# A change to a kernel

A Trainium2 kernel in Tile. Each change is traced through the code before it is run; then its result is given, and at the end why.

## The inputs

From the reference program:

~~~python
D_MODEL = 1024
BATCH = 1
SEQ = 256
DEPTH = 4
N_MIXERS = 3
MOBA_HEADS = 8
MOBA_HEAD_DIM = D_MODEL // MOBA_HEADS
MOBA_BLOCK = 256
MOBA_TOPK = 3
MOBA_Q_BLOCK = 64
SCONV_WIDTH = 3
GDN_HEADS = 8
GDN_HEAD_DIM = D_MODEL // GDN_HEADS
GDN_CONV_WIDTH = 4
GDN_CHUNK = 64
FFN_DIM = 2816
FFN_CONV_WIDTH = 3
NORM_EPS = 1e-6
NEG_INF = -1e30
N_MOBA = (DEPTH + 2) // 3
N_SCONV = (DEPTH + 1) // 3
N_GDN = DEPTH // 3
kernel_name = 'hybrid_moba_shortconv_gdn_convffn'
_drawn_inputs = setup_inputs
def setup_inputs(seed: int = 0) -> dict:
    key = jax.random.key(seed)
    ks = jax.random.split(key, 24)
    f32 = jnp.float32
    d = D_MODEL
    def dense(k, shape):
        return jax.random.normal(k, shape, f32) * (shape[-2] ** -0.5)
    def gain(k, shape):
        return 1.0 + 0.02 * jax.random.normal(k, shape, f32)
    def conv(k, shape):
        return jax.random.normal(k, shape, f32) * (shape[-2] ** -0.5)
    dt = jnp.exp(jax.random.uniform(ks[14], (N_GDN, GDN_HEADS), f32, math.log(1e-3), math.log(1e-1)))
    return {
        'x': jax.random.normal(ks[0], (BATCH, SEQ, d), f32),
        'mix_norm': gain(ks[1], (DEPTH, d)),
        'ffn_norm': gain(ks[2], (DEPTH, d)),
        'final_norm': gain(ks[3], (d,)),
        'moba_w_qkv': dense(ks[4], (N_MOBA, d, 3 * d)),
        'moba_w_o': dense(ks[5], (N_MOBA, d, d)),
        'sconv_w_in': dense(ks[6], (N_SCONV, d, 3 * d)),
        'sconv_conv': conv(ks[7], (N_SCONV, SCONV_WIDTH, d)),
        'sconv_w_out': dense(ks[8], (N_SCONV, d, d)),
        'gdn_w_in': dense(ks[9], (N_GDN, d, 4 * d + 2 * GDN_HEADS)),
        'gdn_conv': conv(ks[10], (N_GDN, GDN_CONV_WIDTH, 3 * d)),
        'gdn_a_log': jnp.log(jax.random.uniform(ks[11], (N_GDN, GDN_HEADS), f32, 1.0, 16.0)),
        'gdn_dt_bias': dt + jnp.log(-jnp.expm1(-dt)),
        'gdn_norm': gain(ks[12], (N_GDN, GDN_HEAD_DIM)),
        'gdn_w_o': dense(ks[13], (N_GDN, d, d)),
        'ffn_w_up': dense(ks[15], (DEPTH, d, 2 * FFN_DIM)),
        'ffn_conv': conv(ks[16], (DEPTH, FFN_CONV_WIDTH, 2 * FFN_DIM)),
        'ffn_w_down': dense(ks[17], (DEPTH, FFN_DIM, d)),
    }
def setup_inputs(seed=0):
    import zlib
    import numpy as np
    out = dict(_drawn_inputs(seed))
    spreads = {}
    factors = {}
    for name, (base, spread) in spreads.items():
        noise = np.random.default_rng([zlib.crc32(name.encode()), seed]).standard_normal(out[name].shape)
        drawn = base * np.exp(spread * noise) if base else spread * noise
        out[name] = jnp.asarray(drawn.astype(out[name].dtype))
    for name, factor in factors.items():
        out[name] = (out[name] * factor).astype(out[name].dtype)
    return out
~~~

## The kernel

This version passes the check below. Parts that the changes do not touch are left out, as marked.

~~~python
from contextlib import ExitStack
import numpy as np
import concourse.bass as bass
import concourse.tile as tile
from concourse import mybir
from concourse._compat import with_exitstack
F32 = mybir.dt.float32
F32R = mybir.dt.float32r
AF = mybir.ActivationFunctionType
ALU = mybir.AluOpType
PSUM = bass.MemoryType.PSUM
P = 128
D = 1024
T = 256
DEPTH = 4
KB = D // P
H = 8
FFN = 2816
FB = FFN // P
EPS = 1e-6
CH = 8
CW = CH * P
N_MOBA, N_SCONV, N_GDN = 2, 1, 1
G_H = 4
BLK = 16
NB = 6
GDN_FILL = "q0 q1 q2 q3 q4 q5 q6 q7 v0 z0 v1 v2 v3 z1 z2 z3"
PRIO = (1, 0)
WARM = 5
OUT = [slice(0, 1), slice(1, 3), slice(3, 5), slice(5, 7), slice(7, 8)]
TILE = 0.327
LAG = 1.75
L_HEAD, L_SOFTMAX, L_TURN, L_MIX, L_READY = 3.5, 9.0, 1.0, 2.5, 0.5
L_QK, L_V, L_LEN, L_SYS, L_BLOCKS, L_JOIN, L_XI, L_PM, L_OUT = 6.0, 6.0, 1.0, 0.5, 6.0, 13.0, 1.0, 2.5, 1.0
PV_MIX = 0
PV_FFN = PV_MIX + DEPTH * KB
PV_FIN = PV_FFN + DEPTH * KB
PV_SC = PV_FIN + KB
PV_GC = PV_SC + 3 * KB
PV_FC = PV_GC + 4 * 3 * KB
PV_GN = PV_FC + DEPTH * 3 * 2 * FB
PV_N = PV_GN + 1
C_ID = 0
C_ONE = C_ID + P
C_BASE = C_ONE + P
C_TRI = C_BASE + 3 * P
C_NEG = C_TRI + P
C_BD = C_NEG + P
C_LV = C_BD + P
C_UP = C_LV + P
C_EO = C_UP + P
C_ST = C_EO + 2
C_N = C_ST + 2 * H
def constants():
# ... lines 55 to 71 left out
    return c
def plan(n_k, *cuts):
    return [(g, ks) for groups, cut in cuts for ks in (range(cut), range(cut, n_k)) for g in groups if ks]
PAIRS = [(n, n + 1) for n in range(0, KB, 2)]
PLAN_ALL = plan(KB, (PAIRS, KB))
PLAN_HALVES = plan(KB, (PAIRS, KB // 2))
PLAN_DOWN = plan(FB, (PAIRS[:2], FB - 5), (PAIRS[2:3], FB), ([(KB - 2,), (KB - 1,)], FB))
QK_GROUPS = [(0, 1)] + [(h,) for h in range(2, H)]
class Stream:
    RAW, AHEAD, FINE = 4, 5, 4
    def __init__(self, nc, pool, dram, n):
        self.nc, self.pool, self.dram, self.n = nc, pool, dram, n
        self.raw, self.parts = {}, {}
        self.loaded = self.split = self.piece = 0
        self.at = 0
        self.later = []
    def pieces(self, c):
        n = 2 if c < self.FINE else 1
        return [slice(i * CW // n, (i + 1) * CW // n) for i in range(n)]
    def load_piece(self):
        c = self.loaded
        if c < self.n:
            if self.piece == 0:
                self.raw[c] = self.pool.tile([P, CW], F32, name="wraw", bufs=self.RAW)
# ... lines 96 to 103 left out
    def load(self):
        c = self.loaded
        while self.loaded == c and c < self.n:
            self.load_piece()
    def convert(self):
        c = self.split
        if c < self.n:
# ... lines 111 to 113 left out
            hi = self.pool.tile([P, CW], F32R, name="whi", bufs=self.AHEAD + 1)
            lo = self.pool.tile([P, CW], F32R, name="wlo", bufs=self.AHEAD + 1)
# ... lines 116 to 120 left out
            self.load()
    def take(self, n=1):
        c, o = divmod(self.at, CH)
        if o == 0:
            self.parts.pop(c - 1, None)
            while self.split < min(self.n, c + self.AHEAD):
                self.convert()
        self.at += n
        hi, lo = self.parts[c]
        s = slice(o * P, (o + n) * P)
        return hi[:, s], lo[:, s]
class Weave:
    def __init__(self):
        self.t, self.done, self.steps = 0.0, {}, []
    def set(self, name, lag=0.0):
        self.done[name] = self.t + lag
    def add(self, step):
        self.steps.append([self.t, step])
    def due(self, at):
        return max((self.done.get(n, 1e9) for n in at), default=self.t) if isinstance(at, tuple) else at
    def pump(self):
        while True:
            step = next((s for s in self.steps if self.due(s[0]) <= self.t), None)
            if step is None:
                return
            try:
                cost, wait = next(step[1])
                self.t += cost
                step[0] = wait if isinstance(wait, tuple) else self.t + wait
            except StopIteration:
                self.steps.remove(step)
    def until(self, at):
        while self.due(at) > self.t:
            self.t = min([self.due(at)] + [self.due(s[0]) for s in self.steps])
            assert self.t < 1e9, (at, [s[0] for s in self.steps])
            self.pump()
    def run(self, fill):
        for f in fill:
            if isinstance(f, tuple):
                self.until(f)
            else:
                self.t += f
            self.pump()
        while self.steps:
            self.until(min(self.due(s[0]) for s in self.steps))
            self.pump()
@with_exitstack
def trunk(ctx: ExitStack, tc: tile.TileContext, xT, wstream, pvec, cst, wba, hv, out):
    nc = tc.nc
    V, S, G = nc.vector, nc.scalar, nc.gpsimd
    keep = ctx.enter_context(tc.tile_pool(name="keep", bufs=1))
    wpool = ctx.enter_context(tc.tile_pool(name="wpool", bufs=1))
    psum = ctx.enter_context(tc.tile_pool(name="psum", bufs=1, space=PSUM))
    tmp = ctx.enter_context(tc.tile_pool(name="tmp", bufs=2))
    x = keep.tile([P, KB, T], F32, name="x")
    xht = keep.tile([P, KB, T], F32R, name="xh")
    xlt = keep.tile([P, KB, T], F32R, name="xl")
    xh, xl = [[z[:, k, :] for k in range(KB)] for z in (xht, xlt)]
    pv = keep.tile([P, PV_N], F32, name="pv")
    cs = keep.tile([P, C_N], F32, name="cs")
    xg = []
    half8 = keep.tile([P, 2, 8], F32, name="half8")
    V.memset(half8[:, 0], -0.5)
    V.memset(half8[:, 1], 0.5)
    warm = keep.tile([P, 8], F32, name="warm")
    S.activation(warm, half8[:, 0], AF.Square)
    ws = Stream(nc, wpool, wstream, wstream.shape[0])
    nc.sync.dma_start(out=pv[:, :PV_SC], in_=pvec[:, :PV_SC])
    for k in range(KB):
        nc.sync.dma_start(out=x[:, k], in_=xT[:, k])
        ws.load_piece()
    nc.sync.dma_start(out=cs[:, :C_TRI], in_=cst[:, :C_TRI])
    ws.later = [(pv[:, PV_SC:], pvec[:, PV_SC:]), (cs[:, C_TRI:], cst[:, C_TRI:])]
    class Tensor:
        last = None
        def matmul(self, *a, **k):
            self.last = nc.tensor.matmul(*a, **k)
        def transpose(self, *a, **k):
            self.last = nc.tensor.transpose(*a, **k)
    PE = Tensor()
    idle = keep.tile([P, T], F32, name="idle")
    V.memset(idle, 0.0)
    for _ in range(WARM):
        PE.matmul(psum.tile([P, 512], F32, name="sm", bufs=4)[:, :T], lhsT=idle[:, :P], rhs=idle,
                  start=True, stop=True)
    def after(inst):
        tc.add_manual_dep(inst.ins, PE.last.ins.name, mybir.DependencyInfo(
            mybir.DependencyClass.NoSync, mybir.DependencyReason.SCHED_ONLY), reason="a DMA's latency")
# ... lines 209 to 211 left out
    def bank(tag, bufs=4):
        return psum.tile([P, 512], F32, name=tag, bufs=bufs)
    def col(c):
        return pv[:, c:c + 1]
    sums = []
    def feed(n, gain, square=True):
        xn = x[:, n, :]
        if gain is not None:
            S.activation(xh[n], xn, AF.Copy, scale=col(gain + n))
            V.scalar_tensor_tensor(xl[n], xn, col(gain + n), xh[n].bitcast(F32),
                                   op0=ALU.mult, op1=ALU.subtract)
        if square:
            squares(n, KB - 1 if gain is None else KB)
        if gain is None:
            S.activation(xg[0][:, n, :], xn, AF.Copy, scale=col(PV_FIN + n))
    def squares(n, apart=KB):
        if n == 0:
            sums.clear()
        sq = tmp.tile([P, T], F32, name="sq", bufs=5)
        S.activation(sq, x[:, n, :], AF.Square)
        if 0 < n < apart:
            G.tensor_add(sums[0], sums[0], sq)
        else:
            sums.append(sq)
    wv = Weave()
    ctx.enter_context(tc.manual_schedule(engines={mybir.EngineType.PE}))
    class Norm:
        def steps(self, copy=True):
            wv.done.pop("norm", None)
            if not sums:
                for n in range(KB):
                    squares(n)
            ps = bank("sm")
            for i, sq in enumerate(sums):
                for j in range(2):
                    PE.matmul(ps[:, j:j + 1], lhsT=sq[:, j * P:(j + 1) * P], rhs=ones[:, 0:1],
                              start=(i == 0 and j == 0), stop=(i == len(sums) - 1), skip_group_check=True)
            ms = tmp.tile([P, 2], F32, name="ms")
            V.tensor_scalar(ms, ps[:, 0:2], 1.0 / D, EPS, op0=ALU.mult, op1=ALU.add)
            self.rt = tmp.tile([P, 2], F32, name="rt")
            G.tensor_tensor(self.rt, ms, half8[:, 0, 0:2], op=ALU.pow)
            yield 0.3, 1.5 * LAG
            pb = bank("sm")
            for j in range(2):
                PE.matmul(pb[:, j * P:(j + 1) * P], lhsT=self.rt[:, j:j + 1].to_broadcast([P, P]), rhs=ident,
                          start=True, stop=True)
            self.rb = pb[:, :T]
            if copy:
                self.rb = tmp.tile([P, T], F32, name="rb")
                S.copy(self.rb, pb[:, :T])
            self.rb2 = self.rb.unsqueeze(1).to_broadcast([P, 2, T])
            wv.set("norm")
            yield 0.45, 0
    def product(ps, n, rh, rl):
        for k in range(n):
            wh, wl = ws.take()
            PE.matmul(ps, lhsT=wh, rhs=rh[k], start=(k == 0), stop=False, skip_group_check=True)
            PE.matmul(ps, lhsT=wh, rhs=rl[k], start=False, stop=False, skip_group_check=True)
            PE.matmul(ps, lhsT=wl, rhs=rh[k], start=False, stop=(k == n - 1), skip_group_check=True)
            yield TILE
    def products(pss, ks, n, rh, rl, width=2):
        for k in ks:
            for ps in pss:
                for g in range(width):
                    wh, wl = ws.take()
                    po = ps[:, g * T:(g + 1) * T]
                    first, last = k == 0 and g == 0, k == n - 1
                    PE.matmul(po, lhsT=wh, rhs=rh[k], start=first, stop=False, skip_group_check=True)
                    PE.matmul(po, lhsT=wh, rhs=rl[k], start=False, stop=False, skip_group_check=True)
                    PE.matmul(po, lhsT=wl, rhs=rh[k], start=False, stop=last, skip_group_check=True)
                yield width * TILE
    def pairs(z):
        return z.rearrange("p (g t) -> p g t", g=2)
    def residual(n_k, rh, rl, gain, order, needs=None):
        pss = {}
        for blocks, ks in order:
            n, w = blocks[0], len(blocks)
            if needs:
                yield needs[ks.start]
            if ks.start == 0:
                pss[n] = bank("mm")
            yield from products([pss[n]], ks, n_k, rh, rl, w)
            if ks.stop == n_k:
                xn = x[:, n:n + w, :]
                V.tensor_add(xn, xn, pss.pop(n)[:, :w * T].rearrange("p (g t) -> p g t", g=w))
                for n in blocks:
                    feed(n, gain)
    def split(dst_h, dst_l, src):
        S.copy(dst_h, src)
        V.tensor_sub(dst_l, src, dst_h.bitcast(F32))
    def conv(y, u, taps):
        S.activation(y, u, AF.Copy, scale=col(taps[0]))
        for d, c in enumerate(taps[1:], 1):
            V.scalar_tensor_tensor(y[:, d:], u[:, :T - d], col(c), y[:, d:], op0=ALU.mult, op1=ALU.add)
    def ffn(l, gain):
        base = PV_FC + l * 3 * 2 * FB
        nm = Norm()
        with tc.tile_pool(name=f"ffn{l}", bufs=1) as pool:
            ah = pool.tile([P, FB, T], F32R, name="ah")
            al = pool.tile([P, FB, T], F32R, name="al")
            def gate(j, ps):
                yield 0, ("norm",)
                u = pool.tile([P, 2, T], F32, name="u", bufs=2)
                V.tensor_mul(u, pairs(ps), nm.rb2)
                y = pool.tile([P, 2, T], F32, name="y", bufs=2)
                for g in range(2):
                    conv(y[:, g, :], u[:, g, :],
                         [base + k * 2 * FB + g * FB + j for k in (2, 1, 0)])
                S.activation(y[:, 0, :], y[:, 0, :], AF.Silu)
                a = pool.tile([P, T], F32, name="a", bufs=2)
                V.tensor_mul(a, y[:, 0, :], y[:, 1, :])
                split(ah[:, j, :], al[:, j, :], a)
            def fill():
                for j in range(FB):
                    ps = bank("mm")
                    yield from products([ps], range(KB), KB, xh, xl)
                    if j == 0:
                        wv.add(nm.steps())
                    wv.add(gate(j, ps))
                yield from residual(FB, [ah[:, j, :] for j in range(FB)], [al[:, j, :] for j in range(FB)],
                                    gain, PLAN_DOWN)
            wv.run(fill())
    def moba(gain):
        scale = P ** -0.5
        nm = Norm()
        with tc.tile_pool(name="moba", bufs=1) as pool:
            rq = pool.tile([P, 2, T], F32, name="rq")
            pT = pool.tile([P, H, 3, P], F32, name="pT")
            v = pool.tile([P, 2, D], F32, name="v")
            oh = pool.tile([P, H, T], F32R, name="oh")
            ol = pool.tile([P, H, T], F32R, name="ol")
            rows = (slice(0, P), slice(P, 3 * P))
            def head(h, ps):
                yield 0, ("norm",)
                if h == 0:
                    V.tensor_scalar(rq[:, 0, :], nm.rb, -scale, None, op0=ALU.mult)
                    V.tensor_copy(rq[:, 1, :], nm.rb)
                qk = pool.tile([P, 2, T], F32, name="qk", bufs=2)
                V.tensor_mul(qk, pairs(ps), rq)
                nb = pool.tile([P, 3 * P], F32, name="nb", bufs=2)
                S.mul(nb, cs[:, C_BASE:C_BASE + 3 * P], 2.0 ** -(h + 1))
                yield 0, L_HEAD
                sc = bank("sm")
                PE.matmul(sc[:, :P], lhsT=qk[:, 0, :P], rhs=qk[:, 1, :P], start=True, stop=True)
                PE.matmul(sc[:, P:3 * P], lhsT=qk[:, 0, P:], rhs=qk[:, 1, :], start=True, stop=True)
                p = pool.tile([P, 3 * P], F32, name="p", bufs=2)
                st = pool.tile([P, 6], F32, name="st", bufs=2)
                for i, s in enumerate(rows):
                    V.tensor_tensor_reduce(out=p[:, s], in0=sc[:, s], in1=nb[:, s], scale=1.0, scalar=3e38,
                                           op0=ALU.add, op1=ALU.min, accum_out=st[:, i:i + 1])
                    S.activation(p[:, s], p[:, s], AF.Exp, bias=st[:, i:i + 1], scale=-1.0,
                                 accum_out=st[:, 2 + i:3 + i])
                V.reciprocal(st[:, 4:6], st[:, 2:4])
                for i, s in enumerate(rows):
                    V.tensor_scalar(p[:, s], p[:, s], st[:, 4 + i:5 + i], None, op0=ALU.mult)
                yield 0.65, L_SOFTMAX
                pt = bank("sm")
                for i in range(3):
                    PE.transpose(pt[:, i * P:(i + 1) * P], p[:, i * P:(i + 1) * P], ident)
                S.copy(pT[:, h].rearrange("p a b -> p (a b)"), pt[:, :3 * P])
                wv.set(f"p{h}", L_TURN)
                yield 0.16, 0
            def mix(half, pss):
                for t in range(2):
                    S.activation(v[:, t, half * 512:(half + 1) * 512], pss[t], AF.Copy, scale=nm.rt[:, t:t + 1])
                yield 0, L_MIX
                for h in range(4 * half, 4 * half + 4):
                    yield 0, (f"p{h}",)
                    po = bank("sm")
                    hs = slice(h * P, (h + 1) * P)
                    PE.matmul(po[:, :T], lhsT=v[:, 0, hs], rhs=pT[:, h, 0:2, :], start=True, stop=False)
                    PE.matmul(po[:, P:T], lhsT=v[:, 1, hs], rhs=pT[:, h, 2, :], start=False, stop=True)
                    split(oh[:, h, :], ol[:, h, :], po[:, :T])
                    yield 0.65, 0
                wv.set(f"o{half}", L_READY)
            def fill():
                for n in list(wv.done):
                    if n != "norm":
                        wv.done.pop(n)
                for hs in QK_GROUPS:
                    pss = [bank("mm") for _ in hs]
                    yield from products(pss, range(KB), KB, xh, xl)
                    if hs[0] == 0:
                        wv.add(nm.steps())
                    for h, ps in zip(hs, pss):
                        wv.add(head(h, ps))
                for half in range(2):
                    pss = [bank("mm") for _ in range(2)]
                    for k in range(KB):
                        wh, wl = ws.take(4)
                        for t in range(2):
                            th, tl = xh[k][:, t * P:(t + 1) * P], xl[k][:, t * P:(t + 1) * P]
                            PE.matmul(pss[t], lhsT=th, rhs=wh, start=(k == 0), stop=False)
                            PE.matmul(pss[t], lhsT=tl, rhs=wh, start=False, stop=False)
                            PE.matmul(pss[t], lhsT=th, rhs=wl, start=False, stop=(k == KB - 1))
                        yield 4 * TILE
                    wv.add(mix(half, pss))
                yield from residual(H, [oh[:, h, :] for h in range(H)], [ol[:, h, :] for h in range(H)], gain,
                                    PLAN_HALVES, {0: ("o0",), KB // 2: ("o1",)})
            wv.run(fill())
    def sconv(gain):
        nm = Norm()
        with tc.tile_pool(name="sconv", bufs=1) as pool:
            r2 = pool.tile([P, T], F32, name="r2")
            yh = pool.tile([P, KB, T], F32R, name="yh")
            yl = pool.tile([P, KB, T], F32R, name="yl")
            def gate(j, pcx, pb):
                yield 0, ("norm",)
                if j == 0:
                    V.tensor_mul(r2, nm.rb, nm.rb)
                c = pool.tile([P, T], F32, name="c", bufs=2)
                V.tensor_mul(c, pcx[:, :T], r2)
                V.tensor_mul(c, c, pcx[:, T:])
                y = pool.tile([P, T], F32, name="y", bufs=2)
                conv(y, c, [PV_SC + k * KB + j for k in (2, 1, 0)])
                V.tensor_mul(y, y, nm.rb)
                V.tensor_mul(y, y, pb[:, :T])
                split(yh[:, j, :], yl[:, j, :], y)
            def fill():
                for j in range(KB):
                    pcx, pb = bank("mm"), bank("mm")
                    yield from products([pcx], range(KB), KB, xh, xl)
                    if j == 0:
                        wv.add(nm.steps())
                    yield from product(pb[:, :T], KB, xh, xl)
                    wv.add(gate(j, pcx, pb))
                yield from residual(KB, [yh[:, j, :] for j in range(KB)], [yl[:, j, :] for j in range(KB)], gain,
                                    PLAN_ALL)
            wv.run(fill())
    def gdn(gain):
        nm = Norm()
        NS = 2 * G_H
        with tc.tile_pool(name="gdn", bufs=1) as pool, \
                tc.tile_pool(name="gdn_dram", bufs=2, space=bass.MemoryType.DRAM) as dram:
            wb = pool.tile([P, KB, 2 * H], F32, name="wb")
            hp = pool.tile([P, 2 * H], F32, name="hp")
            nc.sync.dma_start(out=wb, in_=wba)
            nc.sync.dma_start(out=hp, in_=hv)
            ws2 = pool.tile([P, KB, 4 * H], F32R, name="ws2")
            S.copy(ws2[:, :, :2 * H], wb)
            V.tensor_sub(ws2[:, :, 2 * H:], wb, ws2[:, :, :2 * H].bitcast(F32))
            bt = pool.tile([P, 2, H], F32, name="bt")
            g = pool.tile([P, 2, H], F32, name="g")
            gc = pool.tile([P, 3, H], F32, name="gc")
            dl = pool.tile([P, H], F32, name="dl")
            eg = pool.tile([P, H], F32, name="eg")
            neg = pool.tile([P, H], F32, name="neg")
            yh, yl = {}, {}
            def big(dt=F32):
                return pool.tile([P, NS, P], dt, name="big", bufs=NB)
            def taps(q, h):
                return [PV_GC + k * 3 * KB + q * KB + h for k in (3, 2, 1, 0)]
            def gates():
                e = pool.tile([P, 2, H], F32, name="e")
                ea = pool.tile([P, H], F32, name="ea")
                pg = bank("sm")
                for k in range(KB):
                    PE.matmul(pg[:4 * H, :T], lhsT=ws2[:, k, :], rhs=xh[k], start=(k == 0), stop=False)
                    PE.matmul(pg[:4 * H, :T], lhsT=ws2[:, k, :], rhs=xl[k], start=False, stop=(k == KB - 1))
                yield 1.75, ("norm",)
                gs = pool.tile([4 * H, T], F32, name="gs")
                S.copy(gs, pg[:4 * H, :T])
                yield 0, LAG
                pba = bank("sm")
                for t in range(2):
                    PE.matmul(pba[:, t * 16:(t + 1) * 16], lhsT=gs[:, t * P:(t + 1) * P],
                              rhs=cs[:4 * H, C_ST:C_ST + 2 * H], start=True, stop=True)
                for t in range(2):
                    V.tensor_scalar(bt[:, t, :], pba[:, t * 16:t * 16 + H], nm.rt[:, t:t + 1], None, op0=ALU.mult)
                    V.scalar_tensor_tensor(g[:, t, :], pba[:, t * 16 + H:t * 16 + 16], nm.rt[:, t:t + 1], hp[:, H:],
                                           op0=ALU.mult, op1=ALU.add)
# ... lines 483 to 487 left out
                S.activation(e, e, AF.Ln, bias=1.0)
                V.tensor_scalar(bt, bt, 1.0, None, op0=ALU.add)
                V.reciprocal(bt, bt)
                V.scalar_tensor_tensor(g, g, 0.0, e, op0=ALU.max, op1=ALU.add)
                V.scalar_tensor_tensor(g, g, -1.0, ea.unsqueeze(1).to_broadcast([P, 2, H]),
                                       op0=ALU.mult, op1=ALU.mult)
                yield 0, 5 * LAG
                pg = bank("sm")
                PE.matmul(pg[:, 0:2 * H], lhsT=tri, rhs=g.rearrange("p a b -> p (a b)"), start=True, stop=False,
                          skip_group_check=True)
                PE.matmul(pg[:, 2 * H:3 * H], lhsT=ones, rhs=g[:, 0, :], start=False, stop=True,
                          skip_group_check=True)
                V.tensor_copy(gc.rearrange("p a b -> p (a b)"), pg[:, :3 * H])
                V.tensor_sub(dl, gc[:, 2, :], gc[:, 0, :])
                S.activation(dl, dl, AF.Exp)
                S.activation(eg, gc[:, 1, :], AF.Exp)
                V.tensor_scalar(neg, eg, -1.0, None, op0=ALU.mult)
                wv.set("gates")
                yield 0.1, LAG
                for s in halves:
                    yield from decays(s)
            class Half:
                def __init__(self, h0):
                    self.h0, self.y = h0, []
            def decays(s):
                s.dt = big().rearrange("p (a t) i -> p a t i", t=2)
                for a2 in range(0, G_H, 2):
                    pd = bank("sm")
                    for q in range(4):
                        h, t = s.h0 + a2 + q // 2, q % 2
# ... lines 518 to 527 left out
            def queries_keys(h, ps):
                yield 0, ("norm",)
                u = pool.tile([P, 2, T], F32, name="u", bufs=4)
                V.tensor_mul(u, pairs(ps), nm.rb2)
                y = pool.tile([P, 2, T], F32, name="yqk", bufs=H)
                for q in range(2):
                    conv(y[:, q, :], u[:, q, :], taps(q, h))
                yield 0, (f"d{G_H}",)
                S.activation(y, y, AF.Silu)
                halves[h // G_H].y.append(y)
                wv.set(f"q{h}", L_QK)
            def lengths(s):
                s.kt = pool.tile([P, G_H, P], F32, name="kt", bufs=2)
                s.rn = pool.tile([P, 2, NS], F32, name="rn", bufs=2)
                sj = pool.tile([P, 2, NS], F32, name="sj", bufs=2)
                sw = pool.tile([P, G_H], F32, name="sw", bufs=2)
                sm = pool.tile([P, 2, NS], F32, name="sums", bufs=2)
                for a in range(G_H):
                    yield 0, (f"q{s.h0 + a}",)
                    pt = bank("sm")
                    for i in range(4):
                        q, t = divmod(i, 2)
                        PE.transpose(pt[:, i * P:(i + 1) * P], s.y[a][:, q, t * P:(t + 1) * P], ident)
                    S.copy(s.kt[:, a, :], pt[:, 2 * P:3 * P])
                    for i in range(4):
                        q, t = divmod(i, 2)
                        m = 2 * a + t
                        jk = pool.tile([P, P], F32, name="jk", bufs=1)
# ... lines 556 to 558 left out
                V.tensor_scalar(sj[:, 0, :], sm[:, 0, :], EPS, float(P), op0=ALU.add, op1=ALU.mult)
                V.tensor_scalar(sj[:, 1, :], sm[:, 1, :], EPS, None, op0=ALU.add)
                for q in (1, 0):
                    G.tensor_tensor(s.rn[:, q, :], sj[:, q, :], half8[:, q, :], op=ALU.pow)
                s.sk = pool.tile([P, NS], F32, name="sk", bufs=2)
# ... lines 564 to 569 left out
            def systems(s):
                s.aq = pool.tile([P, NS, 2, P], F32, name="aq", bufs=2)
                yield 0, (f"d{s.h0}",)
                for a in range(G_H):
                    y = s.y[a]
                    pk = bank("sm")
                    for t in range(2):
                        ts = slice(t * P, (t + 1) * P)
# ... lines 578 to 587 left out
                d1 = dram.tile([NS * row], F32, name="d1")
# ... lines 589 to 595 left out
            def invert(s):
                nb, d1 = P // BLK, s.d1
                bl = pool.tile([NS * nb, BLK, BLK], F32, name="bl", bufs=1)
# ... lines 599 to 602 left out
                xb = pool.tile([NS * nb, BLK, BLK], F32, name="xb", bufs=1)
                xm = pool.tile([NS * nb, BLK, BLK], F32, name="xm", bufs=1)
# ... lines 605 to 613 left out
                d2 = dram.tile([NS, nb, BLK, BLK], F32, name="d2")
                nc.sync.dma_start(out=d2.rearrange("m b j i -> (m b) j i"), in_=xb)
                xc = pool.tile([P, NS, BLK], F32, name="xc", bufs=1)
                with nc.allow_non_contiguous_dma(reason="16 values of a block's row"):
                    nc.sync.dma_start(out=xc, in_=d2.rearrange("m b j i -> (b j) m i"))
                s.xt32 = pool.tile([P, NS, 2, BLK], F32, name="xt32", bufs=2)
# ... lines 620 to 622 left out
            def turn(s):
                s.xi32 = pool.tile([P, NS, 2 * BLK], F32, name="xi32", bufs=2)
                V.transpose(s.xi32.rearrange("p m i -> p (m i)"), s.xt32.rearrange("p m e i -> p (m e i)"))
            def join16(s):
# ... lines 627 to 648 left out
                s.xt, s.xi = big(), pool.tile([P // 2, NS, P // 2], F32, name="xi", bufs=2)
# ... lines 650 to 658 left out
            def join_half(s, n, starts, lower, xi, xt):
# ... lines 660 to 666 left out
                pm = pool.tile([P, NS, n], F32, name="m4", bufs=6)
                for b in starts:
                    dn = slice(b + n, b + 2 * n)
                    S.mul(pm[dn], wide(pp[dn, :NS * n]), -1.0)
                yield 0.7 * len(starts) * n / 32, LAG
                for b in starts:
                    up, dn = slice(b, b + n), slice(b + n, b + 2 * n)
# ... lines 674 to 676 left out
                    if b in lower:
                        pz = bank("sm")
                        for m in range(NS):
                            PE.matmul(cols(pz[dn], m), lhsT=xt(dn, m), rhs=pm[dn, m, :], start=True, stop=True)
                        S.copy(s.xi[dn, :, up], wide(pz[dn, :NS * n]))
                yield 0.7 * (len(starts) + len(lower)) * n / 32, LAG
            def values(h, ps):
                s, a = halves[h // G_H], h % G_H
                yield 0, ("norm",)
                if a == 0:
                    s.r = big().rearrange("p (t a) i -> p t a i", t=2)
                u = pool.tile([P, 2, T], F32, name="u", bufs=4)
                V.tensor_mul(u, pairs(ps), nm.rb2)
                y = pool.tile([P, 2, T], F32, name="u", bufs=4)
                for q in range(2):
# ... lines 692 to 694 left out
                yield 0, (f"l{s.h0}",)
                pt = bank("sm")
                for i in range(4):
                    q, t = divmod(i, 2)
# ... lines 699 to 706 left out
            def solve(s, t):
                pw = bank("sm")
                for a in range(G_H):
                    PE.matmul(pw[:, a * P:(a + 1) * P], lhsT=s.xt[:, 2 * a + t, :], rhs=s.r[:, t, a, :],
                              start=True, stop=True)
                w = pool.tile([P, G_H, P], F32, name="m4", bufs=6)
                S.copy(w.rearrange("p a i -> p (a i)"), pw)
                return w
            def scores(s, t, w):
                po = bank("sm")
                for a in range(G_H):
                    PE.matmul(po[:, a * P:(a + 1) * P], lhsT=s.aq[:, 2 * a + t, 0, :], rhs=w[:, a, :],
                              start=True, stop=True)
                return po
            def finish(s, t, o):
                if t == 0:
                    s.og = big().rearrange("p (a t) i -> p a t i", t=2)
                jk = pool.tile([P, P], F32, name="jk", bufs=1)
                f = pool.tile([P, 2, G_H], F32, name="f", bufs=2)
# ... lines 726 to 732 left out
                on = pool.tile([P, G_H, P], F32, name="m4", bufs=6)
                V.tensor_mul(on, o, f[:, 1, :].unsqueeze(2).to_broadcast([P, G_H, P]))
                yield 0, 2 * LAG
                pt = bank("sm")
                for a in range(G_H):
                    PE.transpose(pt[:, a * P:(a + 1) * P], on[:, a, :], ident)
# ... lines 739 to 742 left out
            def half(s):
                yield from lengths(s)
                yield 0, L_SYS
                yield from systems(s)
                yield from invert(s)
                yield from join16(s)
                yield from join_half(s, 32, (0, 64), (0,), lambda r, m: s.xi32[r, m, :],
                                     lambda r, m: s.xt32[r, m].rearrange("p e i -> p (e i)"))
                yield from join_half(s, 64, (0,), (), lambda r, m: s.xi[:, m, :], lambda r, m: s.xt[r, m, r])
                yield 0, (f"v{s.h0}", f"v{s.h0 + 2}")
                w = solve(s, 0)
                yield 0.87, LAG
                pst = bank("sm")
                for a in range(G_H):
                    PE.matmul(pst[:, a * P:(a + 1) * P], lhsT=s.kt[:, a, :], rhs=w[:, a, :], start=True, stop=True)
                st = pool.tile([P, G_H, P], F32, name="m4", bufs=6)
                S.copy(st.rearrange("p a i -> p (a i)"), pst)
                po = scores(s, 0, w)
                yield 1.74, LAG / 2
                wv.add(finish(s, 0, po.rearrange("p (a i) -> p a i", a=G_H)))
                ps = bank("sm")
                for a in range(G_H):
                    PE.matmul(ps[:, a * P:(a + 1) * P], lhsT=s.y[a][:, 1, P:], rhs=st[:, a, :],
                              start=True, stop=True)
                for a in range(G_H):
                    h = s.h0 + a
                    V.scalar_tensor_tensor(s.r[:, 1, a, :], ps[:, a * P:(a + 1) * P], neg[:, h:h + 1],
                                           s.r[:, 1, a, :], op0=ALU.mult, op1=ALU.add)
                pq = bank("sm")
                for a in range(G_H):
                    PE.matmul(pq[:, a * P:(a + 1) * P], lhsT=s.y[a][:, 0, P:], rhs=st[:, a, :],
                              start=True, stop=True)
                qs = pool.tile([P, G_H, P], F32, name="m4", bufs=6)
                V.tensor_mul(qs, pq.rearrange("p (a i) -> p a i", a=G_H),
                             eg[:, s.h0:s.h0 + G_H].unsqueeze(2).to_broadcast([P, G_H, P]))
                yield 1.74, LAG
                w = solve(s, 1)
                yield 0.87, LAG
                po = scores(s, 1, w)
                V.tensor_add(qs, qs, po.rearrange("p (a i) -> p a i", a=G_H))
                yield 0.87, LAG
                yield from finish(s, 1, qs)
                for h in range(s.h0, s.h0 + G_H, 2):
                    yield 0, (f"z{h}", f"f{s.h0}")
                    output(h)
                wv.set(f"o{s.h0 // G_H}", L_OUT)
            zs = {}
            def gate(h, ps):
                yield 0, ("norm",)
                z = zs[h] = pool.tile([P, 2, T], F32, name="z", bufs=4)
                V.tensor_mul(z, pairs(ps), nm.rb2)
                S.activation(z, z, AF.Silu)
                wv.set(f"z{h}")
            def output(h):
                n, a = divmod(h, G_H)
                if a == 0:
                    yh[n], yl[n] = [big(F32R).rearrange("p (a t) i -> p a (t i)", t=2) for _ in range(2)]
                    for b in range(G_H):
                        yhs[h + b], yls[h + b] = yh[n][:, b, :], yl[n][:, b, :]
                z = zs.pop(h)
                o2 = halves[n].og[:, a:a + 2].rearrange("p a t i -> p a (t i)")
                V.scalar_tensor_tensor(z, o2, col(PV_GN), z, op0=ALU.mult, op1=ALU.mult)
                split(yh[n][:, a:a + 2, :], yl[n][:, a:a + 2, :], z)
            halves = [Half(0), Half(G_H)]
            yhs, yls = {}, {}
            def fill():
                for n in list(wv.done):
                    if n != "norm":
                        wv.done.pop(n)
                for job in GDN_FILL.split():
                    ps = bank("mm")
                    yield from products([ps], range(KB), KB, xh, xl)
                    if job == "q0":
                        wv.add(nm.steps())
                        wv.add(gates())
                        for n in PRIO:
                            wv.add(half(halves[n]))
                    n = int(job[1:])
                    wv.add({"q": queries_keys, "v": values, "z": gate}[job[0]](n if job[0] == "q" else 2 * n, ps))
                yield from residual(KB, yhs, yls, gain, PLAN_HALVES, {0: ("o0",), KB // 2: ("o1",)})
            wv.run(fill())
    for n in range(KB):
        feed(n, PV_MIX, square=False)
    subs = []
    for l in range(DEPTH):
        kind = l % 3
        subs.append((lambda g, l=l, kind=kind: moba(g) if kind == 0 else sconv(g) if kind == 1
                     else gdn(g), PV_FFN + l * KB))
        subs.append((lambda g, l=l: ffn(l, g), PV_MIX + (l + 1) * KB if l + 1 < DEPTH else None))
    for f, g in subs:
        if g is None:
            fin = ctx.enter_context(tc.tile_pool(name="fin", bufs=1))
            xg.append(fin.tile([P, KB, T], F32, name="xg"))
        f(g)
    nm = Norm()
    wv.add(nm.steps(copy=False))
    wv.run([])
    for i, n in enumerate(OUT):
# ... lines 841 to 843 left out
def tiles(w, cols):
    k = w.shape[0] // P
    t = w.reshape(k, P, w.shape[1] // P, P).transpose(2, 0, 1, 3)
    return t[np.asarray(cols)].reshape(-1, P, P)
def turns(t, n, g):
    return t.reshape(-1, g, n, P, P).transpose(0, 2, 1, 3, 4)
def planned(w, order):
    t = tiles(w, range(KB)).reshape(KB, -1, P, P)
    return np.concatenate([t[list(g), ks.start:ks.stop].swapaxes(0, 1).reshape(-1, P, P) for g, ks in order])
def pack(t):
    return t.reshape(-1, CH, P, P).transpose(0, 2, 1, 3).reshape(-1, P, CW)
def layout(a):
    a = {k: np.asarray(v) for k, v in a.items()}
    parts = []
    n_of = [0, 0, 0]
    for l in range(DEPTH):
# ... lines 860 to 862 left out
        if kind == 0:
            w = a["moba_w_qkv"][j]
            qk = [turns(tiles(w, [c for h in hs for c in (h, H + h)]), KB, 2 * len(hs)) for hs in QK_GROUPS]
            parts.append(pack(np.concatenate([t.reshape(-1, P, P) for t in qk])))
            v = w[:, 2 * D:].reshape(KB, P, 2, 4, P).transpose(2, 0, 3, 1, 4).reshape(-1, P, P)
            parts.append(pack(v))
            parts.append(pack(planned(a["moba_w_o"][j], PLAN_HALVES)))
        elif kind == 1:
            w = a["sconv_w_in"][j]
            cx = turns(tiles(w, [c for i in range(KB) for c in (KB + i, 2 * KB + i)]), KB, 2)
            b = tiles(w, range(KB)).reshape(KB, KB, P, P)
            parts.append(pack(np.concatenate([cx.reshape(KB, 2 * KB, P, P), b], 1)))
            parts.append(pack(planned(a["sconv_w_out"][j], PLAN_ALL)))
        else:
            w = a["gdn_w_in"][j][:, :4 * D]
            cols = []
            for job in GDN_FILL.split():
                n = int(job[1:])
                cols += {"q": [n, H + n], "v": [2 * H + 2 * n, 2 * H + 2 * n + 1],
                         "z": [3 * H + 2 * n, 3 * H + 2 * n + 1]}[job[0]]
            parts.append(pack(turns(tiles(w, cols), KB, 2)))
            parts.append(pack(planned(a["gdn_w_o"][j], PLAN_HALVES)))
        parts.append(pack(turns(tiles(a["ffn_w_up"][l], [c for i in range(FB) for c in (i, FB + i)]), KB, 2)))
        parts.append(pack(planned(a["ffn_w_down"][l], PLAN_DOWN)))
    cols = lambda z: z.reshape(-1, P).T
    pvec = np.concatenate([cols(a[k]) for k in ("mix_norm", "ffn_norm", "final_norm", "sconv_conv",
                                                "gdn_conv", "ffn_conv", "gdn_norm")], 1)
    return {
        "xT": np.ascontiguousarray(a["x"][0].T.reshape(KB, P, T).transpose(1, 0, 2)),
        "wstream": np.concatenate(parts, 0),
# ... lines 893 to 895 left out
        "hv": np.ascontiguousarray(np.broadcast_to(
            np.concatenate([a["gdn_a_log"][0], a["gdn_dt_bias"][0]])[None], (P, 2 * H))),
    }
def kernel(**inputs):
    import concourse.bacc as bacc
    from concourse.bass_utils import run_bass_kernel_spmd
    arrays = layout(inputs)
    nc = bacc.Bacc("TRN2", target_bir_lowering=False, num_devices=1)
    args = [nc.dram_tensor(n, v.shape, mybir.dt.from_np(v.dtype), kind="ExternalInput").ap()
            for n, v in arrays.items()]
    args.append(nc.dram_tensor("out", (P, KB, T), F32, kind="ExternalOutput").ap())
# ... lines 907 to 909 left out
    got = r.results[0]["out"]
    return np.ascontiguousarray(got.transpose(1, 0, 2).reshape(D, T).T)[None]
~~~

## The check

Each version is built for the chip and then run in the instruction-level simulator with its race detector on. The run must end, and the outputs must be finite and agree with the reference within bounds. A version can fail by a data race, a semaphore race, a deadlock, NaN or inf, wrong values, a read of memory that it has not written, or a refusal by the build. The simulator fills memory that was never written with NaN and refuses most reads of bytes that still belong to an earlier tile. Tile gives a tile its slot at its first write; tiles of one tag take their slots in the order in which the code first writes them, while other ready work may be reordered; a deadlock over slots is found when the kernel is built.

## Change 1, to the kernel above

~~~diff
--- before.py
+++ after.py
@@ -280,22 +280,32 @@
                     PE.matmul(po, lhsT=wh, rhs=rl[k], start=False, stop=False, skip_group_check=True)
                     PE.matmul(po, lhsT=wl, rhs=rh[k], start=False, stop=last, skip_group_check=True)
                 yield width * TILE
+    def wide_products(pss, ks, n, rw):
+        for k in ks:
+            for ps in pss:
+                wh, wl = ws.take()
+                PE.matmul(ps, lhsT=wh, rhs=rw[k], start=(k == 0), stop=False, skip_group_check=True)
+                PE.matmul(ps[:, :T], lhsT=wl, rhs=rw[k][:, :T], start=False, stop=(k == n - 1), skip_group_check=True)
+                yield TILE
     def pairs(z):
         return z.rearrange("p (g t) -> p g t", g=2)
-    def residual(n_k, rh, rl, gain, order, needs=None):
+    def residual(n_k, rw, gain, order, needs=None):
         pss = {}
         for blocks, ks in order:
-            n, w = blocks[0], len(blocks)
             if needs:
                 yield needs[ks.start]
             if ks.start == 0:
-                pss[n] = bank("mm")
-            yield from products([pss[n]], ks, n_k, rh, rl, w)
+                for n in blocks:
+                    pss[n] = bank("mm")
+            yield from wide_products([pss[n] for n in blocks], ks, n_k, rw)
             if ks.stop == n_k:
-                xn = x[:, n:n + w, :]
-                V.tensor_add(xn, xn, pss.pop(n)[:, :w * T].rearrange("p (g t) -> p g t", g=w))
                 for n in blocks:
+                    ps, xn = pss.pop(n), x[:, n, :]
+                    V.tensor_add(xn, xn, ps[:, T:])
+                    V.tensor_add(xn, xn, ps[:, :T])
                     feed(n, gain)
+    def side_by_side(z):
+        return z.rearrange("p q t -> p (q t)")
     def split(dst_h, dst_l, src):
         S.copy(dst_h, src)
         V.tensor_sub(dst_l, src, dst_h.bitcast(F32))
@@ -307,8 +317,7 @@
         base = PV_FC + l * 3 * 2 * FB
         nm = Norm()
         with tc.tile_pool(name=f"ffn{l}", bufs=1) as pool:
-            ah = pool.tile([P, FB, T], F32R, name="ah")
-            al = pool.tile([P, FB, T], F32R, name="al")
+            aw = pool.tile([P, FB, 2, T], F32R, name="aw")
             def gate(j, ps):
                 yield 0, ("norm",)
                 u = pool.tile([P, 2, T], F32, name="u", bufs=2)
@@ -320,7 +329,7 @@
                 S.activation(y[:, 0, :], y[:, 0, :], AF.Silu)
                 a = pool.tile([P, T], F32, name="a", bufs=2)
                 V.tensor_mul(a, y[:, 0, :], y[:, 1, :])
-                split(ah[:, j, :], al[:, j, :], a)
+                split(aw[:, j, 0, :], aw[:, j, 1, :], a)
             def fill():
                 for j in range(FB):
                     ps = bank("mm")
@@ -328,8 +337,7 @@
                     if j == 0:
                         wv.add(nm.steps())
                     wv.add(gate(j, ps))
-                yield from residual(FB, [ah[:, j, :] for j in range(FB)], [al[:, j, :] for j in range(FB)],
-                                    gain, PLAN_DOWN)
+                yield from residual(FB, [side_by_side(aw[:, j]) for j in range(FB)], gain, PLAN_DOWN)
             wv.run(fill())
     def moba(gain):
         scale = P ** -0.5
@@ -338,8 +346,7 @@
             rq = pool.tile([P, 2, T], F32, name="rq")
             pT = pool.tile([P, H, 3, P], F32, name="pT")
             v = pool.tile([P, 2, D], F32, name="v")
-            oh = pool.tile([P, H, T], F32R, name="oh")
-            ol = pool.tile([P, H, T], F32R, name="ol")
+            ow = pool.tile([P, H, 2, T], F32R, name="ow")
             rows = (slice(0, P), slice(P, 3 * P))
             def head(h, ps):
                 yield 0, ("norm",)
@@ -381,7 +388,7 @@
                     hs = slice(h * P, (h + 1) * P)
                     PE.matmul(po[:, :T], lhsT=v[:, 0, hs], rhs=pT[:, h, 0:2, :], start=True, stop=False)
                     PE.matmul(po[:, P:T], lhsT=v[:, 1, hs], rhs=pT[:, h, 2, :], start=False, stop=True)
-                    split(oh[:, h, :], ol[:, h, :], po[:, :T])
+                    split(ow[:, h, 0, :], ow[:, h, 1, :], po[:, :T])
                     yield 0.65, 0
                 wv.set(f"o{half}", L_READY)
             def fill():
@@ -406,15 +413,13 @@
                             PE.matmul(pss[t], lhsT=th, rhs=wl, start=False, stop=(k == KB - 1))
                         yield 4 * TILE
                     wv.add(mix(half, pss))
-                yield from residual(H, [oh[:, h, :] for h in range(H)], [ol[:, h, :] for h in range(H)], gain,
-                                    PLAN_HALVES, {0: ("o0",), KB // 2: ("o1",)})
+                yield from residual(H, [side_by_side(ow[:, h]) for h in range(H)], gain, PLAN_HALVES, {0: ("o0",), KB // 2: ("o1",)})
             wv.run(fill())
     def sconv(gain):
         nm = Norm()
         with tc.tile_pool(name="sconv", bufs=1) as pool:
             r2 = pool.tile([P, T], F32, name="r2")
-            yh = pool.tile([P, KB, T], F32R, name="yh")
-            yl = pool.tile([P, KB, T], F32R, name="yl")
+            yw = pool.tile([P, KB, 2, T], F32R, name="yw")
             def gate(j, pcx, pb):
                 yield 0, ("norm",)
                 if j == 0:
@@ -426,7 +431,7 @@
                 conv(y, c, [PV_SC + k * KB + j for k in (2, 1, 0)])
                 V.tensor_mul(y, y, nm.rb)
                 V.tensor_mul(y, y, pb[:, :T])
-                split(yh[:, j, :], yl[:, j, :], y)
+                split(yw[:, j, 0, :], yw[:, j, 1, :], y)
             def fill():
                 for j in range(KB):
                     pcx, pb = bank("mm"), bank("mm")
@@ -435,8 +440,7 @@
                         wv.add(nm.steps())
                     yield from product(pb[:, :T], KB, xh, xl)
                     wv.add(gate(j, pcx, pb))
-                yield from residual(KB, [yh[:, j, :] for j in range(KB)], [yl[:, j, :] for j in range(KB)], gain,
-                                    PLAN_ALL)
+                yield from residual(KB, [side_by_side(yw[:, j]) for j in range(KB)], gain, PLAN_ALL)
             wv.run(fill())
     def gdn(gain):
         nm = Norm()
@@ -456,7 +460,7 @@
             dl = pool.tile([P, H], F32, name="dl")
             eg = pool.tile([P, H], F32, name="eg")
             neg = pool.tile([P, H], F32, name="neg")
-            yh, yl = {}, {}
+            yw = {}
             def big(dt=F32):
                 return pool.tile([P, NS, P], dt, name="big", bufs=NB)
             def taps(q, h):
@@ -796,15 +800,15 @@
             def output(h):
                 n, a = divmod(h, G_H)
                 if a == 0:
-                    yh[n], yl[n] = [big(F32R).rearrange("p (a t) i -> p a (t i)", t=2) for _ in range(2)]
+                    yw[n] = [big(F32R).rearrange("p (a q t) i -> p a q (t i)", q=2, t=2) for _ in range(2)]
                     for b in range(G_H):
-                        yhs[h + b], yls[h + b] = yh[n][:, b, :], yl[n][:, b, :]
+                        yws[h + b] = side_by_side(yw[n][b // 2][:, b % 2])
                 z = zs.pop(h)
                 o2 = halves[n].og[:, a:a + 2].rearrange("p a t i -> p a (t i)")
                 V.scalar_tensor_tensor(z, o2, col(PV_GN), z, op0=ALU.mult, op1=ALU.mult)
-                split(yh[n][:, a:a + 2, :], yl[n][:, a:a + 2, :], z)
+                split(yw[n][a // 2][:, :, 0, :], yw[n][a // 2][:, :, 1, :], z)
             halves = [Half(0), Half(G_H)]
-            yhs, yls = {}, {}
+            yws = {}
             def fill():
                 for n in list(wv.done):
                     if n != "norm":
@@ -819,7 +823,7 @@
                             wv.add(half(halves[n]))
                     n = int(job[1:])
                     wv.add({"q": queries_keys, "v": values, "z": gate}[job[0]](n if job[0] == "q" else 2 * n, ps))
-                yield from residual(KB, yhs, yls, gain, PLAN_HALVES, {0: ("o0",), KB // 2: ("o1",)})
+                yield from residual(KB, yws, gain, PLAN_HALVES, {0: ("o0",), KB // 2: ("o1",)})
             wv.run(fill())
     for n in range(KB):
         feed(n, PV_MIX, square=False)
~~~

### Trace

1. The diff in order, no judgement yet.
- `wide_products` is new. It makes one `ws.take()` per block and k, one 512-column matmul of `wh` into a whole bank, and one 256-column matmul of `wl` into `ps[:, :T]`.
- `residual` takes `rw` instead of `rh, rl`. It takes one `bank("mm")` per block instead of one per group, and makes two `V.tensor_add` per block.
- `side_by_side` is new and flattens `[P, 2, T]` to `[P, 512]`.
- In `ffn`, `ah`/`al` become `aw [P, FB, 2, T]`.
- In `moba`, `oh`/`ol` become `ow [P, H, 2, T]`.
- In `sconv`, `yh`/`yl` become `yw [P, KB, 2, T]`.
- In `gdn`, the two `big(F32R)` tiles are re-viewed as `p a q (t i)`, and `yhs`/`yls` become `yws`.
- The plans, `layout`, and `bank`'s default of 4 buffers are untouched.

2. Weight order. Does the new loop consume tiles in the order in which `planned` packed them? `planned` takes `t[list(g), ks.start:ks.stop].swapaxes(0, 1)`, which is k outer and block inner. The old loop was k, then the one `ps`, then `g`. The new loop is k, then `ps` over the blocks. For group (0, 1), the trips give (k0, b0), (k0, b1), (k1, b0) and so on to the last k in both. The takes match.

3. Arithmetic. The wide matmul gives `wh·rh` in columns 0–255 and `wh·rl` in 256–511, since `rw[k]` is hi then lo. The second adds `wl·rh` to columns 0–255. The sum of both halves is the old three-term product. `start=(k == 0)` is on the wide matmul only, and it covers the whole bank. By the Trainium skill's page on PSUM, that flag clears the bank's written bits and sets those of its output columns, so the later flagless matmuls accumulate. Each block now owns its bank, so no other block's start clears it. The values are sound.

4. Group end. Columns 256–511 never receive `stop=True`; does that matter to the reading `tensor_add`? In `gates`, `pg[:, 0:2 * H]` is written with `stop=False` only, the stop falls on `2 * H:3 * H`, and `tensor_copy` reads both. That form, with the same `skip_group_check=True`, already runs. The skill's PSUM page also gives the last-matmul flag no observable effect on hardware.

5. Operand legality. The moving operand is 512 columns of F32R, and the output is 512 fp32 = 2048 bytes, exactly one bank. Each `V.tensor_add(xn, xn, ps[:, T:])` has one PSUM input and one SBUF input, within the one-PSUM-input limit. `xn = x[:, n, :]` is `[P, 256]` and matches. The second add reads the first's result on the same engine; Tile tracks that dependency.

6. New names and views.
- `aw[:, j]` is `[P, 2, T]` and flattens contiguously. Both halves are written by `split` in `gate(j, ps)`.
- `ow[:, h]` is written by `split` in `mix`, ahead of `wv.set(f"o{half}")`.
- `yw[:, j]` in `sconv` is written by its gate.
- In `gdn`, `[P, 8, 128]` with q=2, t=2 gives a=2, hence `[P, 2, 2, 256]` per tile. For b=0..3, `b // 2` is 0,0,1,1 and `b % 2` is 0,1,0,1. `output` runs with a=0 and a=2, so `a // 2` selects tile 0 then tile 1, and `split` writes both heads of it, shape `[P, 2, 256]`, equal to `z`.
- Two `big` tiles per half are used, as before.
- All byte totals in SBUF are unchanged: FB·2·T equals two FB·T tiles.

7. PSUM banks. `sm` has 4 buffers and `mm` has 4, each tile `[P, 512]` fp32 = one bank. That is 8 banks, all there are. How many `mm` tiles are now open at once under each plan?
- `PLAN_ALL`: the cut is KB, so each pair has `range(8)` and the empty second range is dropped. A pair opens 2 banks and closes them before the next needs more. It fits.
- `PLAN_DOWN`: pairs (0,1) and (2,3) run `range(17)`, then `range(17, 22)`. Four banks are open together, exactly 4. Pair (4,5) then takes 2 as pair (0,1) is drained, then come the singles 6 and 7. It fits.
- `PLAN_HALVES = plan(KB, (PAIRS, KB // 2))`: the comprehension loops over ks first, then over groups. The order is (0,1),(2,3),(4,5),(6,7) with `range(0, 4)`, then the same four with `range(4, 8)`. Formerly each pair had one bank, so 4 were open. Now each block has one, so 8 are open before any closes.

8. `PLAN_HALVES` by hand, in `moba` of layer 0. Trip 1: `pss[0]`, `pss[1]` take two slots. Trip 2: `pss[2]`, `pss[3]` take the other two, once the earlier `mm` tiles (the value banks) are freed by `mix`. Trip 3: the first wide matmul to `pss[4]` is its first write and needs a fifth slot.

A slot comes free only when an `mm` tile's last accessor is done. For `pss[0]` that is `V.tensor_add(xn, xn, ps[:, :T])`, reached at `ks.stop == n_k`, in trip 5. That add needs block 0's matmuls for k=4..7, also in trip 5.

9. Could a reordering open the slot? Trip 5's matmuls would have to run before trip 3's. `ctx.enter_context(tc.manual_schedule(engines={mybir.EngineType.PE}))` names the tensor engine's order as the written one. Trip 5 stands behind trip 3 in that order, and trip 3 waits for the add behind trip 5. The cycle is PE (block 4, k=0) → slot of some block 0–3 → VectorE add → PE (that block, k=4..7) → PE (block 4, k=0). No `sm` bank can serve, since slots are per tag. The wait names `needs` only postpone the weaving; they free nothing.

10. `gdn` also uses `PLAN_HALVES`, so it would hit the same cycle later, as would `moba` in layer 3. No other changed place showed a fault.

11. Weighing. Arithmetic, weight order, views and operands hold. The slot cycle is certain on every schedule, since eight accumulators are live over four slots in the first sublayer. It is a slot deadlock, so the build itself should find it before any value is computed. The forecast is a deadlock.

Verdict before the run: it deadlocks (chance of passing: 3 in 100).

### Result

The version deadlocked.

~~~text
DeadlockException: Deadlock detected!
Tile mm_1103 (needed by I-1111, InstMatmult from kernel.py::197) is waiting for a slot of tag 'mm' (without tag= or offset=, a tile's tag is its name) of pool 'psum' (bufs=4); all of that tag's slots are held by mm_1035, mm_1036, mm_1079, mm_1080.
Tile whi_1151 (needed by I-1153, InstTensorCopy from kernel.py::117) is waiting for a slot of tag 'whi' (without tag= or offset=, a tile's tag is its name) of pool 'wpool' (bufs=6); all of that tag's slots are held by whi_1015, whi_1037, whi_1081, whi_1105, whi_1129, whi_997.
Tile wraw_1155 (needed by I-1156, InstDMACopy from kernel.py::97) is waiting for a slot of tag 'wraw' (without tag= or offset=, a tile's tag is its name) of pool 'wpool' (bufs=4); all of that tag's slots are held by wraw_1041, wraw_1085, wraw_1109, wraw_1133.
If the tiles on a line above must be live at the same time, raise bufs= for their tag or give some of them another tag.
  line 911, in kernel: with tile.TileContext(nc) as tc:
~~~

## Trying a fix

Steps 7 to 9 found this fault: mm_1103 is block 4's accumulator, and mm_1035, mm_1036, mm_1079 and mm_1080 are those of blocks 0 to 3. `PLAN_HALVES` must keep four blocks open at most; changing it also repacks the weights and covers `gdn`.

~~~diff
--- before.py
+++ after.py
@@ -75,5 +75,5 @@
 PAIRS = [(n, n + 1) for n in range(0, KB, 2)]
 PLAN_ALL = plan(KB, (PAIRS, KB))
-PLAN_HALVES = plan(KB, (PAIRS, KB // 2))
+PLAN_HALVES = plan(KB, (PAIRS[:2], KB // 2), (PAIRS[2:], KB))
 PLAN_DOWN = plan(FB, (PAIRS[:2], FB - 5), (PAIRS[2:3], FB), ([(KB - 2,), (KB - 1,)], FB))
 QK_GROUPS = [(0, 1)] + [(h,) for h in range(2, H)]
~~~

Blocks 0 to 3 finish before block 4 starts, so four `mm` slots suffice. `planned` reads the same plan, and the `needs` keys stay 0 and 4. In `gdn` the first half's two `yw` tiles now live to the end; beside them the second half's `og` and two `yw` tiles make five of six `big` slots by the printed lines. A left-out `big` user or an error hidden by the deadlock is the remaining risk. Chance of passing: 88 in 100.

The patched version passed the check.

The run confirms that at most four open accumulators fit the `mm` slots and that the repacked weights and the `gdn` views give right values; the patched version was not run on a chip. The patch cures the fault and keeps all the wide matmuls. It gives up overlap: only blocks 0 to 3, no longer all eight, can do their first half of k before `o1`. The `big` count rests partly on left-out lines.

## Why change 1 failed

The message shows block 4's tile waiting for a slot of `mm` while blocks 0 to 3 hold all four. A slot is freed only after its tile's last access, and here that access is an add that needs matmuls written behind block 4's on the tensor engine. Before the change each pair shared one bank, so even `PLAN_HALVES`, which visits all four `PAIRS` before finishing any, needed four `mm` slots and had them. The `whi` and `wraw` lines are likely followers: weight prefetch stuck behind the stopped PE.

On a chip. The build stops while the instructions are being ordered, so no program exists and nothing reaches a chip.

The trace in hindsight. The forecast was right. Steps 7 to 9 decided it, and they hold. The passing run of the patched version bears out step 7 on `PLAN_DOWN` and `PLAN_ALL`, which it leaves as they were. It bears out steps 2 to 6 as well, as far as the check goes: the weight order, the wide matmul, the stop flag, and the views, that of `gdn` included. Step 10's later cases in `gdn` and layer 3 were never reached as failures, because the build stopped at the first cycle; with the new plan both pass.

To carry over. When a change gives each accumulator its own PSUM tile, walk every plan that calls the loop and count the most tiles that must be live at once, each from its first write to its last access, against the tag's `bufs`. With the tensor engine's order fixed as written, a plan that splits k and visits every group before finishing any needs a slot for every accumulator tile in all of them. Where the weights are packed from the same plan, reordering the plan can bring the count down without touching the loop.
